# A change to a kernel

A Trainium2 kernel in Tile. Each change is traced through the code before it is run; then its result is given, and at the end why.

## The inputs

From the reference program:

~~~python
D_MODEL = 1024
BATCH = 1
SEQ = 1024
DEPTH = 2
DEC_BATCH = 8
DEC_SEQ = 4
PAST_LEN = 4096
PAGE_SIZE = 128
HEAD_DIM = 128
N_DIL_HEADS = 4
DIL_GROUPS = ((128, 1), (512, 4), (2048, 16))
N_GROUPS = len(DIL_GROUPS)
DIL_SPAN = 128
ATT_WIDTH = N_DIL_HEADS * HEAD_DIM
N_CROSS_HEADS = 4
CROSS_WIDTH = N_CROSS_HEADS * HEAD_DIM
N_MEM = 256
ROT_DIM = HEAD_DIM // 4
ROPE_THETA = 500000.0
S5_WIDTH = ATT_WIDTH
S5_GROUP = 16
S5_GROUPS = S5_WIDTH // S5_GROUP
S5_STATE = 64
D_FF = 2816
CONV_W = 3
BLOCK = 128
EPS = 1e-6
NEG = -1e30
N_A_LAYERS = (DEPTH + 1) // 2
N_B_LAYERS = DEPTH // 2
QKV_WIDTH = 3 * N_GROUPS * ATT_WIDTH
IN_A = QKV_WIDTH + CROSS_WIDTH
IN_B = S5_WIDTH + CROSS_WIDTH
MIX_OUT = ATT_WIDTH + CROSS_WIDTH
SCALE = HEAD_DIM ** -0.5
kernel_name = 'dilated_s5_hybrid_decode_step'
~~~

The reference program's inputs, by name, type and shape:

~~~text
x_prompt: float32 [1, 1024, 1024]
x_sample: float32 [8, 4, 1024]
cache_win0_kv: float32 [1, 8, 128, 2, 4, 128]
cache_win1_kv: float32 [1, 8, 512, 2, 4, 128]
cache_win2_kv: float32 [1, 8, 2048, 2, 4, 128]
cache_mem_kv: float32 [2, 8, 256, 2, 4, 128]
state_s5: float32 [1, 8, 2, 32, 64]
state_ffn_conv: float32 [2, 8, 2, 5632]
mem_prompt: float32 [1, 256, 1024]
g_mix: float32 [2, 1024]
g_ffn: float32 [2, 1024]
w_in_a: float32 [1, 1024, 5120]
g_q_dil: float32 [1, 3, 128]
g_k_dil: float32 [1, 3, 128]
w_in_b: float32 [1, 1024, 1024]
s5_lam_re: float32 [1, 32, 64]
s5_lam_im: float32 [1, 32, 64]
s5_log_dt: float32 [1, 32]
s5_b_re: float32 [1, 32, 64, 16]
s5_b_im: float32 [1, 32, 64, 16]
s5_c_re: float32 [1, 32, 16, 64]
s5_c_im: float32 [1, 32, 16, 64]
s5_d: float32 [1, 32, 16]
w_glu: float32 [1, 512, 512]
b_glu: float32 [1, 512]
g_mem: float32 [2, 1024]
w_mem_kv: float32 [2, 1024, 1024]
g_q_cross: float32 [2, 128]
g_k_cross: float32 [2, 128]
w_out: float32 [2, 1024, 1024]
w_up: float32 [2, 1024, 5632]
conv_w: float32 [2, 3, 5632]
conv_b: float32 [2, 5632]
w_down: float32 [2, 2816, 1024]
~~~

## The kernel

This version passes the check below. Parts that the changes do not touch are left out, as marked.

~~~python
import math
from collections import deque
from contextlib import ExitStack
import numpy as np
import concourse.bass as bass
import concourse.tile as tile
from concourse import mybir
F32 = mybir.dt.float32
F32R = mybir.dt.float32r
I32 = mybir.dt.int32
AF = mybir.ActivationFunctionType
ALU = mybir.AluOpType
AX = mybir.AxisListType
P = 128
# ... lines 15 to 44 left out
def constants():
# ... lines 46 to 54 left out
    same = (i[:, None] // 64) == (i[None, :] // 64)
# ... lines 56 to 66 left out
    def cs(pos):
        ang = pos.astype(np.float32)[..., None] * inv
        co, si = np.cos(ang).astype(np.float32), np.sin(ang).astype(np.float32)
        return co, si
# ... lines 71 to 96 left out
        self.dma, self.written, self.used, self.rings, self.held = {}, {}, {}, {}, set()
# ... lines 98 to 123 left out
    def bank_free(self, tag, n):
        ring = self.rings.get(tag, ())
        return min((self.used.get(x, 0.0) for x in ring if x not in self.held), default=math.inf) if len(ring) == n else 0.0
    def taken(self, tag):
        return sum(x in self.held for x in self.rings.get(tag, ()))
    def let_go(self, tile_):
        self.held.discard(tile_.tensor.name)
    def note(self, eng, op, args, kw):
        outs = [kw[k] for k in ("out", "accum_out") if kw.get(k) is not None] or [args[0]]
        ins = list(args["out" not in kw:]) + [v for k, v in kw.items() if k not in ("out", "accum_out")]
        ins = [a for a in ins if hasattr(a, "tensor")]
        out = outs[0]
        n = out.free_size()
        src = next((a for a in ins if a.free_size() >= n), out)
        start = max(self.t[eng], self.ready(ins, eng), *(self.used.get(o.tensor.name, 0.0) if o.space == bass.MemoryType.PSUM else 0.0 for o in outs))
        if op == "dma_start":
            if out.space != bass.MemoryType.DRAM:
                start = max(start, self.t["tensor"] - 4.0)
            self.t[eng] = start + (1.0 if eng == "gpsimd" else 0.05)
            self.dma[eng] = max(self.dma.get(eng, 0.0), self.t[eng] + 1.6) + n * out.ap[0][1] * 4 / 350e3
            end = self.dma[eng] + 0.2
        else:
            if eng == "tensor":
                wide = ins[0].dtype == F32
                turn = op == "transpose"
                cost = 0.107 if turn else max(n * 4 / 2400 + 0.008, 0.107) + 0.03 if wide else max(n / 2400, 0.025) + 0.0025
            elif eng == "scalar":
                vecs = sum(hasattr(kw.get(x), "tensor") for x in ("scale", "bias", "accum_out"))
                cost = (0.051 if src.space == bass.MemoryType.PSUM else 0.094) + n * 0.833e-3 + 0.0935 * vecs
            elif eng == "gpsimd":
                cost = 0.147 + n * 2.105e-3
            else:
                k = max(n, src.free_size()) if op.startswith("reduce") else n
                vecs = any(hasattr(kw.get(x), "tensor") for x in ("scalar", "scalar1", "scalar2"))
                fast = op == "tensor_scalar" and all(a.space != bass.MemoryType.PSUM for a in ins + outs)
                cost = 0.065 + 0.065 * vecs + k * 1.04e-3 * (6 if op == "reciprocal" else 0.5 if fast else 1)
            end = self.t[eng] = start + cost
        for o in outs:
            lo, hi = self.span(o)
            w = self.written.setdefault(o.tensor.name, [])
            w[:] = [x for x in w if not (lo <= x[0] and x[1] <= hi)] + [(lo, hi, end, eng if op != "dma_start" else "dma")]
        for a in ins + outs:
            self.used[a.tensor.name] = max(self.used.get(a.tensor.name, 0.0), end)
class MeterEngine:
    OPS = ("matmul", "transpose", "dma_start", "activation", "copy", "square", "memset", "tensor_copy", "tensor_tensor",
           "tensor_scalar", "scalar_tensor_tensor", "tensor_tensor_scan", "tensor_tensor_reduce", "reduce_max", "reduce_sum", "reciprocal")
    def __init__(self, meter, name, engine):
        self.meter, self.name, self.engine = meter, name, engine
    def __getattr__(self, op):
        f = getattr(self.engine, op)
        if op not in self.OPS:
            return f
        def call(*args, **kw):
            self.meter.note(self.name, op, args, kw)
            return f(*args, **kw)
        return call
class Lane:
    def __init__(self):
        self.q, self.gate = deque(), ()
    def append(self, g):
        self.q.append(g)
    def __len__(self):
        return len(self.q)
    def step(self):
        try:
            g = next(self.q[0])
            self.gate = g if isinstance(g, tuple) else () if g is None else (g,)
        except StopIteration:
            self.q.popleft()
            self.gate = ()
# ... lines 194 to 201 stand in the diff
        self.tc, self.nc, self.I, self.O = tc, self.m, I, O
        self.cp = ctx.enter_context(tc.tile_pool(name="cp", bufs=1))
        self.sb = ctx.enter_context(tc.tile_pool(name="sb", bufs=1))
        self.dr = ctx.enter_context(tc.tile_pool(name="dr", bufs=1, space=bass.MemoryType.DRAM))
        self.psd = ctx.enter_context(tc.tile_pool(name="psd", bufs=PD, space=bass.MemoryType.PSUM))
        self.psm = ctx.enter_context(tc.tile_pool(name="psm", bufs=PM, space=bass.MemoryType.PSUM))
        self.uid = 0
        self.lanes = [Lane() for _ in range(14)]
        self.bulk = deque()
        self.bulk_at, self.bulk_on = 80.0, True
        self.xsp = [None] * 8
        self.wplan, self.wraw, self.wsp = [], {}, {}
        self.wi, self.wdeep, self.wlate = 0, 2, {}
        self.wend = math.inf
        self.idle = False
    def _t(self, tag, shape, dt, bufs):
        self.uid += 1
        return self.sb.tile(list(shape), dt, tag=tag, name=f"{tag}{self.uid}", bufs=bufs)
    def A(self, shape=(P, 4, NT), dt=F32R):
        return self._t("A", shape, dt, 4)
    def L(self, shape, dt=F32):
        return self._t("L", shape, dt, 2)
    def B(self, shape=(P, NT), dt=F32):
        return self._t("B", shape, dt, 20)
    def S(self, shape=(P, 256), dt=F32):
        return self._t("S", shape, dt, 14)
    def M(self, shape=(P, 128), dt=F32):
        return self._t("M", shape, dt, 4)
    def T(self, shape, dt=F32):
        return self._t("T", shape, dt, 15)
    def pm(self, shape=(P, 512), hold=False):
        self.uid += 1
        if self.idle and self.m.bank_free("d", PD) < self.m.bank_free("m", PM):
            t = self.psd.tile(list(shape), F32, tag="d", name=f"pd{self.uid}")
            self.m.bank("d", PD, t, hold)
        else:
            t = self.psm.tile(list(shape), F32, tag="m", name=f"pm{self.uid}")
            self.m.bank("m", PM, t, hold)
        return t
    def pd(self):
        while self.m.taken("d"):
            self.pump(True)
        self.uid += 1
        t = self.psd.tile([P, 512], F32, tag="d", name=f"pd{self.uid}")
        self.m.bank("d", PD, t)
        return t
    def c(self, name, lo=0, hi=None):
        o, w = COFF[name]
        return self.const[:, o + lo:o + (w if hi is None else hi)]
    def gate(self, lane):
        if lane.has(WAIT):
            return math.inf
        if lane.side():
            first = self.m.t[lane.gate[0]]
        else:
            first = self.m.bank_free("m", PM) if self.m.taken("m") < PM - 1 else math.inf
            if self.idle and self.m.taken("d") < PD - 1:
                first = min(first, self.m.bank_free("d", PD))
        return max(first, self.due(lane))
    def due(self, lane):
        return self.m.ready(lane.gate[lane.side():], lane.gate[0] if lane.side() else "tensor") if not lane.has(WAIT) else math.inf
    def pump(self, force=False):
        now, moved = self.m.t["tensor"] + 0.1, False
        self.wtick(now)
        for lane in sorted((x for x in self.lanes if len(x)), key=lambda x: (x is self.lanes[2], self.due(x))):
            if len(lane) and lane.has(WAIT):
                lane.step()
                moved |= not lane.has(WAIT)
            for _ in range(4):
                if not len(lane) or self.gate(lane) > now + 0.6 * (lane is self.lanes[2]):
# ... lines 272 to 286 left out
        for _ in range(n):
# ... lines 288 to 295 left out
    def wload(self, i):
        if i >= min(len(self.wplan), self.wend) or i in self.wraw or i in self.wsp:
            return
        aps = self.wplan[i]
        if not isinstance(aps, list):
            aps = [aps]
        raw, k = self.B((P, sum(a.shape[1] for a in aps)) + tuple(aps[0].shape[2:])) if len(aps[0].shape) > 2 else self.B(aps[0].shape), 0
        for a in aps:
            self.nc.sync.dma_start(out=raw[:, k:k + a.shape[1]], in_=a)
            k += a.shape[1]
        self.wraw[i] = raw
# ... lines 307 to 315 left out
    def wtick(self, now):
        for i in range(self.wi, min(self.wi + self.wdeep, len(self.wplan))):
# ... lines 318 to 324 left out
    def wneed(self, i, eng=None):
        if i < min(len(self.wplan), self.wend):
            if i not in self.wsp:
                self.wload(i)
# ... lines 329 to 331 left out
    def wnext(self, ahead=True, eng=None):
        i = self.wi
        self.wneed(i, eng)
        self.wi += 1
        if ahead:
            for j in range(1, 4):
                self.wload(i + j)
# ... lines 339 to 375 left out
        for _ in range(3):
# ... lines 377 to 386 left out
        nc, I = self.nc, self.I
# ... lines 388 to 392 left out
        nc, I = self.nc, self.I
# ... lines 394 to 475 left out
    def mem_keys(self, l, kv, kmt, out):
        nc = self.nc
        while self.mixed < 2 if l else self.xsds < 3:
            yield WAIT
# ... lines 480 to 508 left out
    def start(self):
        nc, I = self.nc, self.I
        mt, gains = self.mem_load(), self.gains()
        next(gains)
        self.wload(0)
        self.xt, self.xdone, self.xturned = [], 0, 0
        self.x_load()
        self.wload(1)
# ... lines 517 to 525 left out
        for _ in gains:
# ... lines 527 to 548 left out
    def x_turn(self):
        nc = self.nc
        for _ in range(2):
            self.x_load()
        for i in range(9):
            r0, n = self.x_rows(i)
            while len(self.xt) <= i:
                yield WAIT
# ... lines 557 to 568 left out
    def x_squares(self):
        for i in range(9):
            while self.xturned <= i:
                yield WAIT
# ... lines 573 to 583 left out
    def x_norm(self):
        nc = self.nc
        for g in range(3):
            while self.xdone < 3 * g + 3:
                yield WAIT
            yield DVE, self.xss[:, 3 * g:3 * g + 3]
            rs = self.rstd_small(self.xss[:, 3 * g:3 * g + 3], (P, 3), 1.0 / D)
            dgs = []
            for j in range(3):
                dgs.append(self.M())
                nc.vector.tensor_scalar(out=dgs[j], in0=self.ident, scalar1=rs[:, j:j + 1], scalar2=None, op0=ALU.mult)
            yield tuple(dgs)
            ps = self.pm()
            for j in range(3):
                n = self.x_rows(3 * g + j)[1]
                nc.tensor.matmul(ps[:, j * P:j * P + n], self.c("ones")[:n], dgs[j][:n, :n], start=True, stop=True)
            c0, n = CG[g]
            nc.scalar.copy(out=self.xsd[:, c0:c0 + n], in_=ps[:, :n])
            self.xsds += 1
    def x_scale(self):
        nc = self.nc
        hi, lo = self.h0
        for j in range(2):
            hi[j], lo[j] = self.A(), self.A()
            for g, (c0, n) in enumerate(CG):
                while self.xsds <= g:
                    yield WAIT
                prev = None
                for k in range(5):
                    if k < 4:
                        if k % 2 == 0:
                            t = self.B((P, 2, 352))
                        y, h, l = t[:, k % 2, :n], hi[j][:, k, c0:c0 + n], lo[j][:, k, c0:c0 + n]
                        yield DVE, self.xsd[:, c0:c0 + n]
                        nc.vector.scalar_tensor_tensor(out=y, in0=self.x[j * 4 + k][:, c0:c0 + n], scalar=self.g_mix(0, j * 4 + k), in1=self.xsd[:, c0:c0 + n], op0=ALU.mult, op1=ALU.mult)
                        nc.scalar.copy(out=h, in_=y)
                    if prev is not None:
                        (nc.gpsimd if k < 4 else nc.vector).tensor_tensor(out=prev[0], in0=prev[1], in1=prev[2].bitcast(F32), op=ALU.subtract)
                        if g == 2:
                            self.h0n = j * 4 + k
                    prev = l, y, h
                del t, y, h, l, prev
        self.xsd = None
        for k in range(8):
            self.spill_x(k)
            yield from self.rest(4)
        self.x, self.xa = [None] * 8, None
    def split_to(self, src, hi, lo):
        self.nc.scalar.copy(out=hi, in_=src)
        self.nc.vector.tensor_tensor(out=lo, in0=src, in1=hi.bitcast(F32), op=ALU.subtract)
    def finish(self, rows, norm=None, spill=False, keep=False):
        nc = self.nc
        ws = [self.wnext(False) for _ in range(2)]
        if norm:
            self.nh, self.normed_to = ([None] * 2, [None] * 2), 0
        def add(i, m, ps):
            c0, n = CG[i]
            xs = self.x[m][:, c0:c0 + n]
            nc.vector.tensor_tensor(out=xs, in0=ps[:, :n], in1=xs, op=ALU.add)
            if norm:
                if m == 0:
                    sqs.append(self.B((P, 3, 352)))
                sq, j = sqs[-1], 0 if m == 0 else 2 - m % 2
                nc.scalar.square(out=sq[:, j, :n], in_=xs)
                if 0 < m < 6:
                    nc.gpsimd.tensor_tensor(out=sq[:, 0, :n], in0=sq[:, 0, :n], in1=sq[:, j, :n], op=ALU.add)
            if keep:
                if i == 0:
                    self.xsp[m] = self.dr.tile([P, NT], F32, name=f"xsp{self.uid}_{m}")
                nc.sync.dma_start(out=self.xsp[m][:, c0:c0 + n], in_=xs)
            if spill and i == 2:
                self.spill_x(m)
            if m == 7:
# ... lines 657 to 665 stand in the diff
                self.wlow(self.wi)
            if norm and i == 0 and m == 4:
                nc.scalar.preload_act_table_set("sqrt_and_others")
            ps = self.dense(2, lambda k: [w[:, m * P:(m + 1) * P] for w in ws[k]], rows, CG[i:i + 1])[0]
            self.pump()
            if last:
                add(*last)
            last = i, m, ps
        del ws
        if norm:
            self.whigh(self.wi + 1)
        add(*last)
        if norm:
            self.wlow(self.wi + 1)
    def norm_group(self, i, sq, g, keep):
        nc, ones = self.nc, self.c("ones")
        c0, n = CG[i]
        toks = [(j, j * P, min(P, n - j * P)) for j in range(3)]
        yield sq
        pt, rs, dgs = self.pm((P, 3, 64), True), self.T((P, 3)), []
        for j, c, r in toks:
            for e in range(3):
                nc.tensor.matmul(pt[:r, j, :], sq[:, e, c:c + r], ones[:, :64], start=e == 0, stop=e == 2)
        del sq
        yield ACT, pt
        for j, c, r in toks:
            nc.scalar.activation(out=rs[:r, j:j + 1], in_=pt[:r, j, 0:1], func=AF.Sqrt, bias=self.c("eps")[:r], scale=1.0 / D)
        self.m.let_go(pt)
        yield DVE, rs
        for j, m, r in ((0, 2, P), (2, 1, 96)):
            nc.vector.reciprocal(out=rs[:r, j:j + m], in_=rs[:r, j:j + m])
        for j, c, r in toks:
            dgs.append(self.M())
            nc.vector.tensor_scalar(out=dgs[j][:r], in0=self.ident[:r], scalar1=rs[:r, j:j + 1], scalar2=None, op0=ALU.mult)
        yield tuple(dgs)
        sd = self.pm(hold=True)
        for j, c, r in toks:
            nc.tensor.matmul(sd[:, c:c + r], ones[:r, :], dgs[j][:r, :r], start=True, stop=True)
        del dgs
        late = deque()
        for k in range(10):
            yield (DVE, sd) if k == 0 else DVE
            if k < 8:
                if k % 3 == 0 and not keep:
                    t = self.B((P, 3, 352))
                if i == 0 and k % 4 == 0:
                    for x in self.nh:
                        x[k // 4] = self.A()
                h, l = (x[k // 4][:, k % 4, c0:c0 + n] for x in self.nh)
                y = self.x[k][:, c0:c0 + n] if keep else t[:, k % 3, :n]
                nc.vector.scalar_tensor_tensor(out=y, in0=self.x[k][:, c0:c0 + n], scalar=g(k), in1=sd[:, :n], op0=ALU.mult, op1=ALU.mult)
                nc.scalar.copy(out=h, in_=y)
                late.append((l, y, h))
            if k == 7:
                self.m.let_go(sd)
            if k >= 2:
                eng = nc.vector if self.m.t["vector"] + 1.0 < self.m.t["gpsimd"] else nc.gpsimd
                l, y, h = late.popleft()
                eng.tensor_tensor(out=l, in0=y, in1=h.bitcast(F32), op=ALU.subtract)
        self.normed_to = i + 1
    def norm_dense(self, cgs, evac):
        nc = self.nc
        hi, lo = self.nh
        ws, todo = [], []
        for i in range(3):
            self.until(lambda: self.normed_to > i)
            if i == 2:
                self.wdeep = 1
                for j in range(2):
                    self.wload(self.wi + j)
# ... lines 736 to 757 left out
    def cross_evac(self, l, h, ps, q, qs, sqs):
        nc = self.nc
        sq = [self.S((P, 256)) for _ in range(4)]
# ... lines 761 to 782 left out
    def cross_p(self, h, b0, q, a, done, kmt, kv, dst):
        nc = self.nc
        t = None
        while not done or not self.keyed:
            yield WAIT
        yield q, a, kmt, kv[0], kv[1]
        for st in range(b0, b0 + 5):
# ... lines 790 to 801 left out
            if st < b0 + 4:
                w = self.S((P, 256))
# ... lines 804 to 807 left out
            if st < b0 + 4:
# ... lines 809 to 816 left out
                t = self.S((P, 2, P))
# ... lines 818 to 822 left out
    def cross_s(self, l, qs, sqs, dst, ring_of, lane=None):
# ... lines 824 to 834 left out
        while ways == 1 and self.crossed < 8:
            yield WAIT
# ... lines 837 to 839 left out
        def half(e):
            for s in range(2):
                fetch(e, s)
            for b in range(e, NB, ways):
# ... lines 844 to 866 left out
                w = self.S((P, 256))
# ... lines 868 to 874 left out
                t = self.S((P, 2, P))
# ... lines 876 to 891 left out
        yield from half(0)
        while self.sides < ways:
            yield WAIT
# ... lines 895 to 911 left out
    def rope(self, x, nb, n, cos, sin):
        nc = self.nc
        xv = x[:, :, 0:32].rearrange("p b (h f) -> p b h f", h=2)
        t1, t2 = self.S((P, nb, 2, 16))[:n], self.S((P, nb, 2, 16))[:n]
# ... lines 916 to 922 left out
        nc, I = self.nc, self.I
# ... lines 924 to 940 left out
    def attn(self, g, h, f, rt, gb):
# ... lines 942 to 969 left out
        for s in range(3):
            while len(f) <= s:
                yield WAIT
# ... lines 973 to 978 left out
            if s == 1:
                yield from normed(toks, gb)
# ... lines 981 to 993 left out
    def scores(self, g, h, part, qT, kT, vt):
# ... lines 995 to 999 left out
        for j in (part, part + 2):
            blocks = [(e, 2 * j + e, 0 if two(2 * j + e) else P) for e in range(2)]
            s, o = self.pm((P, 2, 256), True), self.S((P, 2, 130))
# ... lines 1003 to 1006 left out
            nb, w = self.T((P, 2)), [self.S((P, 256)) for _ in range(2)]
# ... lines 1008 to 1016 left out
            p2, t = self.pm((P, 2, 2, P), True), [self.S((P, 2, P)) for _ in range(2)]
# ... lines 1018 to 1048 left out
    def combine_head(self, h, halves=(0, 1)):
        while self.scored[h] < 6:
            yield WAIT
        for i in halves:
# ... lines 1053 to 1055 left out
            yield from self.combine(row, x01, x2)
# ... lines 1057 to 1059 left out
    def mix_gather(self, j):
        while j and self.sw_done < 12:
            yield WAIT
# ... lines 1063 to 1065 left out
        for h in range(2 * j, 2 * j + 2):
            while self.scored[h] < 8:
                yield WAIT
            r = self.B((P, NPR))
            self.nc.sync.dma_start(out=r, in_=self.xm[h])
            yield from self.split(r, t[:, 0, h % 2, :NPR], t[:, 1, h % 2, :NPR])
# ... lines 1072 to 1083 left out
        tt = nc.vector.tensor_tensor
        tt(out=mx, in0=xs[0][:, :, 128], in1=xs[1][:, :, 128], op=ALU.max)
        tt(out=mx, in0=mx, in1=xs[2][:, :, 128], op=ALU.max)
# ... lines 1087 to 1093 left out
        tt(out=den, in0=fs[:, 0, :], in1=fs[:, 1, :], op=ALU.add)
        tt(out=den, in0=den, in1=fs[:, 2, :], op=ALU.add)
        nc.vector.reciprocal(out=rc, in_=den)
        tt(out=f, in0=f, in1=rc.unsqueeze(1).to_broadcast([P, 3, 4]), op=ALU.mult)
# ... lines 1098 to 1122 left out
    def swa_prep(self, g, h, sm, gb):
        nc, I = self.nc, self.I
# ... lines 1125 to 1129 left out
        st, sv = self.S((NSM, 2, P)), self.M((NSM, P))
# ... lines 1131 to 1145 left out
        while self.sw_done < self.sw_ready - 1:
            yield WAIT
# ... lines 1148 to 1156 left out
    def swa(self, g, h):
        nc, I = self.nc, self.I
# ... lines 1159 to 1186 left out
        while self.sw_ready <= n:
            yield WAIT
# ... lines 1189 to 1192 left out
        def pairs(ci):
            if g == 0:
                yield from ((jj, jj, t, False) for jj in range(8) for t in range(4))
                yield from ((tp, 8 + tp, t, True) for tp in range(4) for t in range(tp, 4))
            else:
                yield from ((jj * 4 + t, ci * 4 + jj, t, False) for jj in range(4) for t in range(4))
                if ci == 1:
                    yield from ((t, 8, t, True) for t in range(4))
# ... lines 1201 to 1219 left out
                yield DVE, sf
                nc.vector.reduce_sum(out=so if g == 0 else sg, in_=sf.rearrange("p j t -> p t j"), axis=AX.X)
                if g > 0:
                    nc.vector.tensor_tensor(out=so, in0=so, in1=al, op=ALU.mult)
                    nc.vector.tensor_tensor(out=so, in0=so, in1=sg, op=ALU.add)
                    for t in range(4):
                        nc.vector.tensor_scalar(out=ov[:, t, :], in0=ov[:, t, :], scalar1=al[:, t:t + 1], scalar2=None, op0=ALU.mult)
            for pi, (sl, j, t, new) in enumerate(pairs(ci)):
                x = ((ks, vs)[s] if new else cur)[:, sl, :]
                if s == 0:
                    nc.vector.tensor_tensor_reduce(out=self.M(), in0=x, in1=q[:, t, :], scale=1.0, scalar=0.0,
                                                   op0=ALU.mult, op1=ALU.add, accum_out=sco[:, j, t:t + 1])
                elif g == 0 and j == 0:
                    nc.vector.tensor_scalar(out=ov[:, t, :], in0=x, scalar1=sco[:, j, t:t + 1], scalar2=None, op0=ALU.mult)
                else:
                    nc.vector.scalar_tensor_tensor(out=ov[:, t, :], in0=x, scalar=sco[:, j, t:t + 1], in1=ov[:, t, :], op0=ALU.mult, op1=ALU.add)
                if pi % 5 == 4:
                    yield DVE
        self.sw_done += 1
    def swa_final(self, j, dst):
        nc = self.nc
        while self.sw_done < 6 * j + 6:
            yield WAIT
        ov = self.ov[:, j * 8:j * 8 + 8]
        ps = self.pm((P, 4, P))
        self.nc.tensor.transpose(ps[:8, 0, :], self.sw_m[:, j * 8:j * 8 + 8], self.ident)
        self.nc.tensor.transpose(ps[:8, 1, :], self.sw_s[:, j * 8:j * 8 + 8], self.ident)
        mt, stt = self.M((8, P)), self.M((8, P))
        nc.scalar.copy(out=mt, in_=ps[:8, 0, :])
        nc.scalar.copy(out=stt, in_=ps[:8, 1, :])
        yield DVE, mt, stt
        mx, den, rc = (self.T((8, 8)) for _ in range(3))
        mv = mt.rearrange("x (b q) -> x b q", q=16)
        sv = stt.rearrange("x (b q) -> x b q", q=16)
        nc.vector.reduce_max(out=mx, in_=mv, axis=AX.X)
        nc.vector.tensor_tensor(out=mv, in0=mv, in1=mx.unsqueeze(2).to_broadcast([8, 8, 16]), op=ALU.subtract)
        yield ACT, mt
        nc.scalar.activation(out=mt, in_=mt, func=AF.Exp, scale=SCALE)
        yield DVE, mt
        nc.vector.tensor_tensor(out=sv, in0=mv, in1=sv, op=ALU.mult)
        nc.vector.reduce_sum(out=den, in_=sv, axis=AX.X)
        nc.vector.reciprocal(out=rc, in_=den)
        nc.vector.tensor_tensor(out=mv, in0=mv, in1=rc.unsqueeze(2).to_broadcast([8, 8, 16]), op=ALU.mult)
        yield mt
        ps = self.pm()
        self.nc.tensor.transpose(ps[:, :8], mt, self.ident[:8, :8])
        wn = self.T((P, 8))
        nc.vector.tensor_copy(out=wn, in_=ps[:, :8])
        yield DVE, wn
        for x in range(8):
            nc.vector.tensor_scalar(out=ov[:, x, :], in0=ov[:, x, :], scalar1=wn[:, x:x + 1], scalar2=None, op0=ALU.mult)
        yield ov
        ps = self.pm((P, 8, 64))
        for x in range(8):
            nc.tensor.matmul(ps[:, x, :], ov[:, x, :], self.c("bones"), start=True, stop=True)
        for a in range(2):
            hs, ls = (dst[:, e, a, NPR:].rearrange("p (b t) -> p t b", t=4) for e in range(2))
            src = ps[:, a * 4:a * 4 + 4, 0:8]
            nc.scalar.copy(out=hs, in_=src)
            nc.vector.tensor_tensor(out=ls, in0=src, in1=hs.bitcast(F32), op=ALU.subtract)
        if j:
            self.ov = self.ring = self.reps = self.sw_m = self.sw_s = None
        self.sw_split = j + 1
    def exp_exact(self, out, x, z):
        nc = self.nc
        ts, stt = nc.vector.tensor_scalar, nc.vector.scalar_tensor_tensor
        xc, n, r, p = z(), z(), z(), z()
        ts(out=xc, in0=x, scalar1=-87.0, scalar2=88.0, op0=ALU.max, op1=ALU.min)
        ts(out=n, in0=xc, scalar1=1.0 / math.log(2.0), scalar2=12582912.0, op0=ALU.mult, op1=ALU.add)
        ts(out=n, in0=n, scalar1=-12582912.0, scalar2=None, op0=ALU.add)
# ... lines 1290 to 1297 stand in the diff
    def sin_of(self, out, th, turn, z):
        nc = self.nc
        ts, stt = nc.vector.tensor_scalar, nc.vector.scalar_tensor_tensor
        n, m, r = z(), z(), z()
# ... lines 1302 to 1307 stand in the diff
        stt(out=r, in0=n, scalar=-c2, in1=r, op0=ALU.mult, op1=ALU.add)
        stt(out=r, in0=n, scalar=-c3, in1=r, op0=ALU.mult, op1=ALU.add)
        ts(out=r, in0=r, scalar1=2 * math.pi * turn, scalar2=None, op0=ALU.add)
        ts(out=r, in0=r, scalar1=-3.1415925, scalar2=3.1415925, op0=ALU.max, op1=ALU.min)
        nc.scalar.activation(out=out, in_=r, func=AF.Sin)
    def s5_phases(self, mag, co, si):
        nc = self.nc
        tt = nc.vector.tensor_tensor
        nc.vector.tensor_copy(out=self.rho, in_=mag)
        for _ in range(3):
            tt(out=self.rho, in0=self.rho, in1=self.rho, op=ALU.mult)
        a, b = ([self.S((P, 16, n)) for _ in range(2)] for n in (9, 17))
        f, s1, s2 = self.S((P, 16, 8)), self.S((P, 16, 8)), self.S((P, 16, 8))
        def unit(r, i, n):
            u, v = f[:, :, :n], s1[:, :, :n]
            tt(out=u, in0=r, in1=r, op=ALU.mult)
            tt(out=v, in0=i, in1=i, op=ALU.mult)
            tt(out=u, in0=u, in1=v, op=ALU.add)
            nc.vector.tensor_scalar(out=u, in0=u, scalar1=-0.5, scalar2=1.5, op0=ALU.mult, op1=ALU.add)
            tt(out=r, in0=r, in1=u, op=ALU.mult)
            tt(out=i, in0=i, in1=u, op=ALU.mult)
        def times(ro, io, r, i, r1, i1, n):
            r1, i1 = (t.unsqueeze(2).to_broadcast([P, 16, n]) for t in (r1, i1))
            u, v = s1[:, :, :n], s2[:, :, :n]
            tt(out=u, in0=r, in1=r1, op=ALU.mult)
            tt(out=v, in0=i, in1=i1, op=ALU.mult)
            tt(out=u, in0=u, in1=v, op=ALU.subtract)
            tt(out=v, in0=r, in1=i1, op=ALU.mult)
# ... lines 1336 to 1341 stand in the diff
            nc.vector.tensor_copy(out=r[:, :, 1], in_=w)
# ... lines 1343 to 1349 stand in the diff
            nc.vector.memset(i[:, :, 0], 0.0)
            if top == 8:
                nc.vector.tensor_copy(out=r[:, :, 1], in_=br[:, :, 16])
# ... lines 1353 to 1374 stand in the diff
        self.d_win = self.dr.tile([P, 16, 2, P], F32, name="d_win")
        self.d_rot = self.dr.tile([P, 16, 2, P], F32, name="d_rot")
        self.d_cl = self.dr.tile([P, 16, 2, P], F32, name="d_cl")
        self.d_t = self.dr.tile([P, 32, P], F32, name="d_t")
        d_ks = self.dr.tile([16, 32, P], F32, name="d_ks")
        zt = [self.S((P, 16, 16)) for _ in range(2)]
        zi = [0]
        def z():
            zi[0] += 1
            return zt[(zi[0] - 1) // 16][:, (zi[0] - 1) % 16, :]
        rows = self.S((16, 2, P))
        nc.gpsimd.dma_start(out=rows[:, 0, :], in_=I["s5_lam_re"][0].rearrange("(i e) p -> i (e p)", e=2))
        nc.gpsimd.dma_start(out=rows[:, 1, :], in_=I["s5_lam_im"][0].rearrange("(i e) p -> i (e p)", e=2))
        ldt, drow, ldr = self.T((16, 2)), self.T((32, 16)), self.M((16, P))
        nc.gpsimd.dma_start(out=ldt, in_=I["s5_log_dt"][0].rearrange("(i e) -> i e", e=2))
        nc.gpsimd.dma_start(out=drow, in_=I["s5_d"][0])
        bre, bim = self.S((P, 16, 16)), self.S((P, 16, 16))
        nc.gpsimd.dma_start(out=bre, in_=I["s5_b_re"][0].rearrange("(i e) p c -> (e p) i c", e=2))
        nc.gpsimd.dma_start(out=bim, in_=I["s5_b_im"][0].rearrange("(i e) p c -> (e p) i c", e=2))
        cn = [self.S((P, 2, P)) for _ in range(2)]
        for ri, nm in enumerate(("s5_c_re", "s5_c_im")):
            v = I[nm][0].rearrange("(f i e) c p -> f e i c p", f=2, e=2)
            for f in range(2):
                for e in range(2):
                    nc.gpsimd.dma_start(out=cn[ri][:, f, e * 64:(e + 1) * 64], in_=v[f, e])
        zero = self.M()
        nc.gpsimd.memset(zero, 0.0)
        nc.gpsimd.dma_start(out=self.d_t, in_=zero.unsqueeze(1).to_broadcast([P, 32, P]))
        yield DVE, ldt
        nc.vector.tensor_copy(out=ldr.rearrange("i (e p) -> i e p", e=2), in_=ldt.unsqueeze(2).to_broadcast([16, 2, 64]))
        yield (rows, ldr, drow, *cn)
        ps = self.pm()
        for j in range(3):
            self.nc.tensor.transpose(ps[:, j * 16:(j + 1) * 16], rows[:, j, :] if j < 2 else ldr, self.ident[:16, :16])
        self.nc.tensor.transpose(ps[:16, 64:96], drow, self.ident[:32, :32])
        dT = self.T((16, 32))
        nc.vector.tensor_copy(out=dT, in_=ps[:16, 64:96])
        ar, ai, ld = z(), z(), z()
        for j, t in enumerate((ar, ai, ld)):
            nc.vector.tensor_copy(out=t, in_=ps[:, j * 16:(j + 1) * 16])
        pc = self.pm((P, 4, P))
        for j in range(4):
            self.nc.tensor.transpose(pc[:, j, :], cn[j // 2][:, j % 2, :], self.ident)
        bc = self.B((P, 4, 16, 16))
        cre, cim, bbr, bbi = (bc[:, j] for j in range(4))
        nc.scalar.copy(out=cre.rearrange("p i c -> p (i c)"), in_=pc[:, 0:2, :].rearrange("p a b -> p (a b)"))
# ... lines 1421 to 1434 stand in the diff
        nc.vector.memset(pwr[:, :, 0], 1.0)
        nc.vector.memset(pwi[:, :, 0], 0.0)
        lr, li = pwr[:, :, 1], pwi[:, :, 1]
        tt(out=lr, in0=mag, in1=co, op=ALU.mult)
        tt(out=li, in0=mag, in1=si, op=ALU.mult)
        t1, t2, den, fr, fi, x1 = (z() for _ in range(6))
        tt(out=t1, in0=ar, in1=ar, op=ALU.mult)
        tt(out=t2, in0=ai, in1=ai, op=ALU.mult)
        tt(out=den, in0=t1, in1=t2, op=ALU.add)
        nc.vector.reciprocal(out=den, in_=den)
        ts(out=x1, in0=lr, scalar1=-1.0, scalar2=None, op0=ALU.add)
        tt(out=t1, in0=x1, in1=ar, op=ALU.mult)
        tt(out=t2, in0=li, in1=ai, op=ALU.mult)
        tt(out=t1, in0=t1, in1=t2, op=ALU.add)
        tt(out=fr, in0=t1, in1=den, op=ALU.mult)
        tt(out=t1, in0=li, in1=ar, op=ALU.mult)
        tt(out=t2, in0=x1, in1=ai, op=ALU.mult)
        tt(out=t1, in0=t1, in1=t2, op=ALU.subtract)
        tt(out=fi, in0=t1, in1=den, op=ALU.mult)
        yield DVE
        a, b = z(), z()
        for k in range(2, 9):
            h = k // 2
            g = k - h
            tt(out=a, in0=pwr[:, :, h], in1=pwr[:, :, g], op=ALU.mult)
            tt(out=b, in0=pwi[:, :, h], in1=pwi[:, :, g], op=ALU.mult)
            tt(out=pwr[:, :, k], in0=a, in1=b, op=ALU.subtract)
            tt(out=a, in0=pwr[:, :, h], in1=pwi[:, :, g], op=ALU.mult)
            tt(out=b, in0=pwi[:, :, h], in1=pwr[:, :, g], op=ALU.mult)
            tt(out=pwi[:, :, k], in0=a, in1=b, op=ALU.add)
            yield DVE
        lm = self.lmat
        nc.vector.tensor_copy(out=lm[:, 0, 0, :], in_=pwr[:, :, 4])
        nc.vector.tensor_copy(out=lm[:, 1, 1, :], in_=pwr[:, :, 4])
        nc.vector.tensor_copy(out=lm[:, 1, 0, :], in_=pwi[:, :, 4])
        ts(out=lm[:, 0, 1, :], in0=pwi[:, :, 4], scalar1=-1.0, scalar2=None, op0=ALU.mult)
        t3 = self.S((P, 16, 16))
        frb, fib = (f.unsqueeze(2).to_broadcast([P, 16, 16]) for f in (fr, fi))
        tt(out=bbr, in0=bre, in1=frb, op=ALU.mult)
        tt(out=t3, in0=bim, in1=fib, op=ALU.mult)
        tt(out=bbr, in0=bbr, in1=t3, op=ALU.subtract)
        tt(out=bbi, in0=bim, in1=frb, op=ALU.mult)
        tt(out=t3, in0=bre, in1=fib, op=ALU.mult)
        tt(out=bbi, in0=bbi, in1=t3, op=ALU.add)
        yield DVE
        dd = [self.S((16, 16, 16)) for _ in range(2)]
        for hf in range(2):
            tt(out=dd[hf], in0=self.ident[:16, :16].unsqueeze(1).to_broadcast([16, 16, 16]),
               in1=dT[:, hf * 16:(hf + 1) * 16].unsqueeze(2).to_broadcast([16, 16, 16]), op=ALU.mult)
        prv = [self.S((P, 16, 8)) for _ in range(2)]
        for tau in range(8):
            nc.vector.tensor_copy(out=prv[0][:, :, tau], in_=pwr[:, :, 7 - tau])
            nc.vector.tensor_copy(out=prv[1][:, :, tau], in_=pwi[:, :, 7 - tau])
        yield DVE
        for q in range(8):
            cl = []
            for i in (2 * q, 2 * q + 1):
                cr_, ci_ = (c[:, i].unsqueeze(1).to_broadcast([P, 9, 16]) for c in (cre, cim))
                pr_, pi_ = (c[:, i].unsqueeze(2).to_broadcast([P, 9, 16]) for c in (pwr, pwi))
                t, o = self.S((P, 9, 16)), [self.S((P, 9, 16)) for _ in range(2)]
                tt(out=o[0], in0=cr_, in1=pr_, op=ALU.mult)
                tt(out=t, in0=ci_, in1=pi_, op=ALU.mult)
                tt(out=o[0], in0=o[0], in1=t, op=ALU.subtract)
                yield DVE
                tt(out=t, in0=cr_, in1=pi_, op=ALU.mult)
                tt(out=o[1], in0=ci_, in1=pr_, op=ALU.mult)
                stt(out=o[1], in0=o[1], scalar=-1.0, in1=t, op0=ALU.mult, op1=ALU.subtract)
                for ri in range(2):
                    nc.gpsimd.dma_start(out=self.d_cl[:, i, ri], in_=o[ri][:, 1:, :].rearrange("p k c -> p (k c)"))
                cl.append(o)
                yield DVE
            yield tuple(t for o in cl for t in o)
            for e in range(2):
# ... lines 1508 to 1513 left out
                ks = self.S((16, 2, P))
# ... lines 1515 to 1522 left out
        for i in range(16):
# ... lines 1524 to 1526 left out
            t, o = self.S((P, 8, 16)), self.S((P, 2, 8, 16))
# ... lines 1528 to 1538 left out
            w = self.S((P, 2, P))
# ... lines 1540 to 1542 left out
    def s5_init(self):
        nc, I = self.nc, self.I
        self.s5u, self.s5b = self.L((P, 32, 144)), self.L((P, 2, 16, 145))
        self.s5r = self.S((P, 2, 16, 8))
# ... lines 1547 to 1556 left out
    def s5_u_evac(self, m, i, ps):
# ... lines 1558 to 1581 left out
        nc.sync.dma_start(out=rot, in_=self.d_rot[:, m * 4:m * 4 + 4])
# ... lines 1583 to 1585 left out
    def s5_states(self, m, win, rot):
        nc = self.nc
        tt = nc.vector.tensor_tensor
# ... lines 1589 to 1604 left out
        wr, wi = (rot[:, :, j, :].unsqueeze(1).to_broadcast([P, 2, 4, P]) for j in range(2))
        t = self.B((P, 2, 4, P))
        for back in range(2):
            yield DVE, bt[:, 1, i0:i1, 17:145], rot
            tt(out=t, in0=x, in1=wi, op=ALU.mult)
# ... lines 1610 to 1619 left out
        del t, rot, x, wr, wi
# ... lines 1621 to 1644 left out
    def s5_final(self):
        nc = self.nc
        tt = nc.vector.tensor_tensor
        bt, sr = self.s5b, self.s5r
        while self.s5_done < 4:
            yield WAIT
        sf = self.S((P, 16, 8, 2))
        sfv = sf.rearrange("p i b r -> p r i b")
        for o in range(2):
            yield DVE
            t = self.S((P, 2, 16, 8))
# ... lines 1656 to 1682 left out
    def glu_in(self):
        self.yhl = self.A(), self.A()
        for m in range(4):
            while self.s5_done <= m:
                yield WAIT
# ... lines 1688 to 1718 left out
    def cross_gather(self, xo, l):
        self.gathered = 0
        while self.crossed < 9:
            yield WAIT
        ts = deque()
        for h in range(5):
# ... lines 1725 to 1728 left out
            if h:
                if h % 2:
                    while l and h == 3 and not self.mixed_out:
                        yield WAIT
                    self.xhl.append(self.L((P, 2, 2, NT), F32R) if l and h == 3 else self.A((P, 2, 2, NT)))
                x = self.xhl[(h - 1) // 2]
                yield from self.split(ts.popleft(), x[:, 0, (h - 1) % 2, :], x[:, 1, (h - 1) % 2, :])
# ... lines 1736 to 1769 left out
    def conv_load(self, l):
        nc, I = self.nc, self.I
        rows = [self.S((44, 2, P)) for _ in range(2)]
# ... lines 1773 to 1775 left out
        self.cw, self.cst = self.S((P, 4, 44)), self.B((P, 44, 18))
# ... lines 1777 to 1797 left out
    def conv_store(self, l):
        nc = self.nc
        so = self.O["s_conv"][l].rearrange("b j c -> (b j) c")
        for q, last in ((0, 7), (3, 9), (1, 15), (4, 17), (2, 21), (5, 21)):
            n = min(8, 44 - q * 8)
            while self.convs <= last:
                yield WAIT
# ... lines 1805 to 1845 left out
        tt = nc.vector.tensor_tensor
# ... lines 1847 to 1873 left out
        tt = nc.vector.tensor_tensor
# ... lines 1875 to 1929 left out
    def up_tiles(self, l, weights):
        nc, y = self.nc, self.x
        tt = nc.vector.tensor_tensor
# ... lines 1933 to 1954 left out
        for ht in range(PLAIN, NHT):
            u, banks = [None] * 2, {}
            for j in range(7):
# ... lines 1958 to 1969 left out
                if ht == NHT - 1 and j in (4, 5):
                    self.wend = math.inf
                    self.wneed(self.wi, nc.gpsimd) if j == 5 else self.wload(self.wi)
# ... lines 1973 to 1977 left out
                if j == 0:
                    sa, s2, s3 = ([self.S((P, QT)) for _ in range(2)] for _ in range(3))
# ... lines 1980 to 2000 left out
        for _ in early:
# ... lines 2002 to 2004 left out
    def up_out(self, ht, ua, ub):
        a, b = self.B(), self.B()
        yield from self.conv_sb(ht, ua, a)
# ... lines 2008 to 2014 left out
        for _ in tail:
# ... lines 2016 to 2018 left out
        yield from gate
# ... lines 2020 to 2042 left out
    def ffn(self, l, *side):
# ... lines 2044 to 2046 left out
        self.wend = self.wi + 2 * PLAIN
# ... lines 2048 to 2051 left out
        def last(ht, ab):
            self.convs = ht + 1
            for _ in self.hidden(ht, *ab):
# ... lines 2055 to 2060 left out
        ab, todo = [], []
        for ht, s in ((ht, s) for ht in range(1, PLAIN) for s in range(2)):
# ... lines 2063 to 2069 left out
            ab.append(self.B())
            for i in range(3):
                ps = self.dense(8, lambda k: (hi[:, k, :], lo[:, k, :]), h, FCG[i:i + 1])[0]
                self.pump()
                if todo:
                    self.conv(*todo.pop())
                    if len(ab) == 3:
                        last(ht - 1, (ab.pop(0), ab.pop(0)))
                todo.append((s * NHT + ht, i, ps, ab[-1]))
        self.conv(*todo.pop())
        last(PLAIN - 1, ab)
        del ab, ps, hi, lo
# ... lines 2082 to 2086 left out
        for g in range(5):
            x, todo = self.hid.pop(g), self.hid_group(g + 1)
            for mm in range(4):
                self.wdeep = 1
                hi, lo = self.wnext(False)
                for j in range(1, 2 if g == 0 else 3):
                    self.wload(self.wi - 1 + j)
# ... lines 2094 to 2137 left out
        I, W = self.I, self.wplan
# ... lines 2139 to 2182 left out
        I, O = self.I, self.O
# ... lines 2184 to 2333 left out
def kernel(**inputs):
    import concourse.bacc as bacc
    from concourse.bass_utils import run_bass_kernel_spmd
# ... lines 2337 to 2349 left out
~~~

## The check

Each version is built for the chip and then run in the instruction-level simulator with its race detector on. The run must end, and the outputs must be finite and agree with the reference within bounds. A version can fail by a data race, a semaphore race, a deadlock, NaN or inf, wrong values, a read of memory that it has not written, or a refusal by the build. The simulator fills memory that was never written with NaN and refuses most reads of bytes that still belong to an earlier tile. Tile gives a tile its slot at its first write; tiles of one tag take their slots in the order in which the code first writes them, while other ready work may be reordered; a deadlock over slots is found when the kernel is built. The race detector takes semaphore waits and drains, with what follows from them, as order. Queue order serves between TensorE's matmuls and transposes, except in the row-tile case below; on another engine it does not order a compute instruction's write after an earlier compute instruction's read, whatever the distance. It also counts as data races, when nothing orders them, two engines on one PSUM bank and 32-partition quadrant, reads included; two matmuls from different row tiles of one tiling mode into one bank and quadrant; and two Pool instructions in which different Q7 cores both read or both write the same 16 partitions, the cores being counted from each operand's start partition. A wait on an engine's compute instruction covers its earlier compute instructions. Most reads of SBUF or PSUM bytes last written under another tensor's name are refused, padding included.

## Change 1, to the kernel above

~~~diff
--- before.py
+++ after.py
@@ -194,8 +194,8 @@
     def has(self, what):
         return bool(self.gate) and self.gate[0] is what
     def side(self):
-        return self.has(DVE) or self.has(ACT)
-DVE, ACT, WAIT = "vector", "scalar", "wait"
+        return self.has(DVE) or self.has(ACT) or self.has(POOL)
+DVE, ACT, POOL, WAIT = "vector", "scalar", "gpsimd", "wait"
 class Kernel:
     def __init__(self, ctx, tc, I, O, dbg=None):
         self.m = Meter(tc.nc)
@@ -657,9 +657,9 @@
                 self.lanes[13].append(self.norm_group(i, sqs.pop(), norm, keep) if norm else self.store_group(i))
         last, sqs = None, []
         for i, m in ((i, m) for i in range(3) for m in range(8)):
-            if norm and i == 2 and m in (2, 5):
+            if norm and (i, m) in ((1, 6), (2, 2)):
                 self.wdeep = 1
-                self.wload(self.wi + (m == 5))
+                self.wload(self.wi + (i == 2))
             if norm and i == 2 and m == 6 and self.wi not in self.wsp:
                 self.whigh(self.wi)
             if norm and i == 2 and m == 7 and self.wi in self.wlate:
@@ -1290,8 +1290,10 @@
         stt(out=r, in0=n, scalar=-0.693359375, in1=xc, op0=ALU.mult, op1=ALU.add)
         stt(out=r, in0=n, scalar=2.12194440e-4, in1=r, op0=ALU.mult, op1=ALU.add)
         ts(out=p, in0=r, scalar1=1.0 / 40320, scalar2=None, op0=ALU.mult)
+        yield DVE
         for f in (5040, 720, 120, 24, 6, 2, 1):
             stt(out=p, in0=p, scalar=1.0 / f, in1=r, op0=ALU.add, op1=ALU.mult)
+        yield DVE
         b = self.T((P, 16), I32)
         ts(out=b, in0=n, scalar1=127.0, scalar2=8388608.0, op0=ALU.add, op1=ALU.mult)
         stt(out=out, in0=p, scalar=1.0, in1=b.bitcast(F32), op0=ALU.add, op1=ALU.mult)
@@ -1302,6 +1304,7 @@
         ts(out=n, in0=th, scalar1=1.0 / (2 * math.pi), scalar2=turn, op0=ALU.mult, op1=ALU.add)
         ts(out=n, in0=n, scalar1=12582912.0, scalar2=None, op0=ALU.add)
         ts(out=n, in0=n, scalar1=-12582912.0, scalar2=None, op0=ALU.add)
+        yield DVE
         c1, c2 = 6.28125, 0.0019350051879882812
         c3 = 2 * math.pi - c1 - c2
         stt(out=r, in0=n, scalar=-c1, in1=th, op0=ALU.mult, op1=ALU.add)
@@ -1336,6 +1339,7 @@
             tt(out=f[:, :, :n], in0=i, in1=r1, op=ALU.mult)
             tt(out=io, in0=v, in1=f[:, :, :n], op=ALU.add)
             nc.vector.tensor_copy(out=ro, in_=u)
+            yield DVE
             unit(ro, io, n)
         br, bi = b
         for w, r in ((co, br), (si, bi)):
@@ -1343,7 +1347,7 @@
         x = br[:, :, 1:2], bi[:, :, 1:2]
         unit(*x, 1)
         for _ in range(3):
-            times(*x, *x, br[:, :, 1], bi[:, :, 1], 1)
+            yield from times(*x, *x, br[:, :, 1], bi[:, :, 1], 1)
             yield DVE
         for r, i, top in ((br, bi, 16), (*a, 8)):
             nc.vector.memset(r[:, :, 0], 1.0)
@@ -1353,22 +1357,26 @@
                 nc.vector.tensor_copy(out=i[:, :, 1], in_=bi[:, :, 16])
             n = 1
             while n < top:
-                times(r[:, :, n + 1:2 * n + 1], i[:, :, n + 1:2 * n + 1], r[:, :, 1:n + 1], i[:, :, 1:n + 1], r[:, :, n], i[:, :, n], n)
+                yield from times(r[:, :, n + 1:2 * n + 1], i[:, :, n + 1:2 * n + 1], r[:, :, 1:n + 1], i[:, :, 1:n + 1], r[:, :, n], i[:, :, n], n)
                 n *= 2
                 yield DVE
+        self.lanes[6].append(self.s5_rot(a, b))
+    def s5_rot(self, a, b):
+        tt = self.nc.gpsimd.tensor_tensor
         for i in range(16):
+            yield POOL, a[0], a[1], b[0], b[1]
             o, t = self.S((P, 2, 8, 16)), self.S((P, 2, 8, 16))
             ar, ai = (a[j][:, i, 0:8].unsqueeze(2).to_broadcast([P, 8, 16]) for j in range(2))
             xr, xi = (b[j][:, i, 0:16].unsqueeze(1).to_broadcast([P, 8, 16]) for j in range(2))
             tt(out=o[:, 0], in0=ar, in1=xr, op=ALU.mult)
             tt(out=t[:, 0], in0=ai, in1=xi, op=ALU.mult)
+            yield POOL
             tt(out=o[:, 1], in0=ar, in1=xi, op=ALU.mult)
             tt(out=t[:, 1], in0=ai, in1=xr, op=ALU.mult)
-            yield DVE
+            yield POOL
             tt(out=o[:, 0], in0=o[:, 0], in1=t[:, 0], op=ALU.subtract)
             tt(out=o[:, 1], in0=o[:, 1], in1=t[:, 1], op=ALU.add)
-            nc.sync.dma_start(out=self.d_rot[:, i], in_=o.rearrange("p r a b -> p r (a b)"))
-            yield DVE
+            self.nc.gpsimd.dma_start(out=self.d_rot[:, i], in_=o.rearrange("p r a b -> p r (a b)"))
     def s5_prep(self):
         nc, I = self.nc, self.I
         tt, ts, stt = nc.vector.tensor_tensor, nc.vector.tensor_scalar, nc.vector.scalar_tensor_tensor
@@ -1421,14 +1429,15 @@
         nc.scalar.copy(out=cim.rearrange("p i c -> p (i c)"), in_=pc[:, 2:4, :].rearrange("p a b -> p (a b)"))
         yield
         dt, xr, th, mag, co, si = (z() for _ in range(6))
-        self.exp_exact(dt, ld, z)
+        yield from self.exp_exact(dt, ld, z)
         yield DVE
         tt(out=xr, in0=ar, in1=dt, op=ALU.mult)
         tt(out=th, in0=ai, in1=dt, op=ALU.mult)
-        self.exp_exact(mag, xr, z)
+        yield from self.exp_exact(mag, xr, z)
         yield DVE
-        self.sin_of(si, th, 0.0, z)
-        self.sin_of(co, th, 0.25, z)
+        yield from self.sin_of(si, th, 0.0, z)
+        yield DVE
+        yield from self.sin_of(co, th, 0.25, z)
         yield DVE, co
         yield from self.s5_phases(mag, co, si)
         pwr, pwi = self.S((P, 16, 9)), self.S((P, 16, 9))
~~~

### Trace

1. Hunks in order.
 - `side` gains `POOL`, the string "gpsimd".
 - `finish`: `wload` of the next weights moves from (2,2),(2,5) to (1,6),(2,2); tag B, 20 slots.
 - `exp_exact`, `sin_of` and `times` gain `yield DVE` and become generators; their callers take `yield from`.
 - `s5_phases` loses its 16-trip rotation loop. `s5_rot(a, b)` takes it over, queued on `self.lanes[6]`, on gpsimd, storing to `d_rot` from the gpsimd queue. It touches tag S, 14 slots.
 - `s5_prep` gains one extra `yield DVE` between the two `sin_of` calls.

2. `POOL`: is the gate usable? `gate` reads `self.m.t[lane.gate[0]]`, and `note` already uses `self.t[eng]` with "gpsimd". `due` slices off `lane.gate[lane.side():]`, so a tuple `(POOL, a[0], ...)` drops the name. A bare `yield POOL` becomes `("gpsimd",)` in `Lane.step`. This is sound.

3. Generators: is any printed call left bare, and so silently empty? `exp_exact` has two calls (dt, mag), `sin_of` two (si, co) and `times` two; all have `yield from`. `unit` contains no yield and stays a plain function. Calls in left-out lines cannot be seen.
 The new yields only let other lanes write instructions in between. `n`, `r`, `p` are slices of `zt`, which this lane alone holds. The number of `z()` calls is unchanged: 3 + 6 + 4 + 4 + 3 + 3 + 6 + 2 = 31, inside the 32 slices of two tiles.

4. `finish`: at (1,6) the new condition loads `self.wi + 0`, at (2,2) `self.wi + 1`. `wload` returns early if the index is in `wraw` or `wsp`, so nothing is loaded twice. The two raw B tiles are taken four and three dense groups sooner. The other B holders at that point (`ws`, `sqs`, `t`, resident tiles) are partly in left-out lines, so the B total cannot be formed. It stays an open minor risk.

5. `s5_rot` operands: `tt = self.nc.gpsimd.tensor_tensor` reads `a`, `b` and writes `o`, `t`, all SBUF tiles from `self.S`. The rule that GpSimd has no PSUM access is not touched. All operands start at partition 0 and span 128, so each Q7 core reads only its own 16 partitions, and the stale-read warning in the Trainium skill's "GPSIMD Engine Reference", about partitions written by a different core, does not bite. Tile orders the vector writes of `a`, `b` before the Pool reads. `o` is fully written in both halves before the DMA.

6. `d_rot`: who writes it before the read `nc.sync.dma_start(out=rot, in_=self.d_rot[:, m * 4:m * 4 + 4])`? Formerly the end of `s5_prep` implied all 16 stores. Now `s5_rot` must be drained separately. Whether lane 6 is drained before `s5_u_evac` lies in left-out lines. Open, but it comes later than the next matter.

7. Tag S: does moving the loop change how long `a` and `b` live? `a, b = ([self.S((P, 16, n)) for _ in range(2)] for n in (9, 17))` makes four S tiles. Before the change, their last reads were written in trip i = 15 of the loop inside `s5_phases`, ahead of `pwr, pwi = self.S(...)`. All four slots were therefore free to be reused by everything later in `s5_prep`. After the change, the last reads are in trip 15 of `s5_rot`, which runs beside, or behind, `s5_prep`.

8. Where is `s5_prep` when `s5_rot` ends? By the meter, a Pool instruction on 128 elements costs 0.147 + 128 × 2.105e-3 = 0.416 us. Six of them plus 1.0 us for the DMA give about 3.5 us a trip, 56 us for 16 trips.
 On vector, `s5_prep` needs before the second `i` of q = 0: about 20 small ops and a reciprocal (2 us), 42 power ops of about 0.08 us (3.5 us), four `lm` ops, six 256-wide ops (2 us), `dd` and `prv` (2 us) and six 144-wide ops (1.3 us). That is near 11 us.
 Vector is shared with other lanes, but a fivefold stretch would be needed to let `s5_rot` finish first. The `d_cl` stores also charge 1.0 us each to gpsimd, slowing `s5_rot` further. If lane 6 already holds work, or holds `s5_prep` itself, `s5_rot` starts later still.

9. Live S tiles at q = 0, with `s5_rot` unfinished:
 - `pwr`, `pwi`: 2, read by all q through `pr_`, `pi_`.
 - `prv`: 2, filled for a use not in the printed lines before the q loop; the `for i in range(16)` block follows.
 - `dd`: 2, read in left-out lines; nothing printed reads them before this point.
 - `a`, `b`: 4, read by the remaining trips.
 - `o[0]`, `o[1]` of i = 0: 2, kept in `cl` and gated by `yield tuple(t for o in cl for t in o)` after i = 1.
 That is 12. For i = 1, first writes come in the order o[0], t, o[1]: 13, 14, 15. The first `t` is dead by then, as are `zt`, `bre`, `bim`, `t3`. The tag has 14 slots: `return self._t("S", shape, dt, 14)`. The current `o`, `t` pair of `s5_rot` adds up to two while in flight, though it can drain.

10. Can a reorder rescue the 15th tile? Tiles of one tag are first written in code order. To free `a` and `b`, all later trips of `s5_rot` must run, and each first writes a new `o` and `t` in S, behind the waiting `o[1]`. To free the `cl` tiles of i = 0, their readers after the yield must run, with `ks = self.S((16, 2, P))` also behind. `pwr` waits for q = 7, `prv` for the block after. Each holder needs an instruction behind the blocked first write, so the cycle closes.

11. Was the old code near this limit? Without `a` and `b` the same point holds 11, and `ks` makes it about 12, so 14 slots leave two or three for other lanes. Elsewhere in the kernel other code also draws on S (`rope` 2, `cross_evac` 4, `scores` several). The four long-lived tiles exceed that room. A part resting on left-out lines is where `dd` is last read; with `pwr`, `a`, `b` certain, `prv` likely, and the in-flight Pool pair and `ks` on top, dropping one `dd` tile would still leave the tag at its limit.

12. Weighing: the new generators, the `POOL` gate and the Pool operands close. The early `wload` and the `d_rot` read stay open in unseen lines. The slot cycle on S, from `a` and `b` outliving `s5_phases` while `s5_prep` asks for up to 15 or more tiles of 14, is met first, since it would be found at the build. The forecast is a deadlock over slots; the main doubt is the pace of lane 6 against `s5_prep`.

Verdict before the run: it deadlocks (chance of passing: 23 in 100).

### Result

The version deadlocked.

~~~text
DeadlockException: Deadlock detected!
Tile S3490_19471 (needed by I-19497, InstTensorTensor from kernel.py::178) is waiting for a slot of tag 'S' of pool 'sb' (bufs=14); all of that tag's slots are held by S3406_18659, S3407_18660, S3408_18661, S3409_18662, S3446_19109, S3447_19110, S3473_19375, S3474_19376, S3475_19379, S3476_19380, S3486_19447, S3487_19448, S3488_19469, S3489_19470.
If the tiles on a line above must be live at the same time, raise bufs= for their tag or give some of them another tag.
  line 2355, in kernel: with tile.TileContext(nc) as tc, ExitStack() as ctx, tc.manual_schedule():
~~~

## Trying a fix

Steps 7 and 9 found it: S3406 to S3409 are likely `a` and `b`, four of the 14 holders while S3490, likely `o[1]`, waits. A repair must write all of `s5_rot` ahead of `pwr, pwi`; running it inside `s5_phases` does so without another slot.

~~~diff
--- before.py
+++ after.py
@@ -1361,5 +1361,5 @@
                 n *= 2
                 yield DVE
-        self.lanes[6].append(self.s5_rot(a, b))
+        yield from self.s5_rot(a, b)
     def s5_rot(self, a, b):
         tt = self.nc.gpsimd.tensor_tensor
~~~

All readers of `a` and `b`, and every rotation pair, now precede `pwr, pwi` in code order, as before the change, so four long-lived tiles and one pair leave the q loop's 14 slots. The rotation stays on Pool, and its stores precede the end of `s5_prep` again. The risk is timing: the POOL gates shift `s5_prep` against other lanes drawing on S, and the earlier `wload` still presses on 20 B slots. A pass is more likely than not. Chance of passing: 69 in 100.

The patched version passed the check.

The pass bears out the cause: with the rotation written ahead of `pwr`, the tag S suffices. "A repair must write all of `s5_rot` ahead" is too strong: slots outside S for the four tiles of `a` and `b` would also take them off the tag. The patch cures the fault but orders more than needed, giving up the rotation's own lane beside `s5_prep`; the work stays on Pool. The patched version was not run on a chip.

## Why change 1 failed

The rule is the check's: tiles of one tag are first written in code order, while other ready work may be reordered, so a holder cannot give up its slot when its last reader itself writes, or waits for, a tile of that tag whose first write is the waiting one or stands behind it. The message supplies the 14 slots. In the kernel before the change the loop ended inside `s5_phases`, before `pwr` was written, so its inputs' slots were free for the rest of `s5_prep`.

On a chip. The build stops while the instructions are being ordered, so no program exists and nothing reaches a chip.

The trace in hindsight. The forecast of a deadlock over slots was right. Steps 7, 9 and 10 decided it: 12 live tiles, then o[0], t and o[1] as 13, 14 and 15, agree with 14 holders and one waiting tile. The numbering likely fits the two trips over `i` in one pass of the q loop, though the message does not show which `q`, with no `o`, `t` pair of `s5_rot` among the holders, so the in-flight pair that steps 9 and 11 allowed for was not needed. Step 9 rested on left-out lines for the readers of `dd` and `prv`, and step 10 for those of `cl`; the message fits all three still being held. Step 8's pace was a meter estimate. The early `wload` of step 4 is unchanged in the patched version, and the check found no fault there. As for step 6, the patched version issues the `d_rot` stores within `s5_prep` again.

To carry over. When a loop is moved to a lane that runs beside its old successor, recount the slots of every tag its inputs hold up to the new last reader, and check whether that reader must itself first write a tile of the same tag, or wait for such a write.
